# Row-halved, two-token-tile matmul order for the mixer's gate-row GEMMs in `gemm_b`

A Trainium2 kernel in Tile, reviewed for correctness before it was run.

## The reference

~~~python
import math
import jax, jax.numpy as jnp
from jax import lax
import numpy as np
D_MODEL = 1024
BATCH = 1
SEQ = 256
DEPTH = 2
CHUNK = 128
N_SGU_GROUPS = 8
SGU_WIDTH = D_MODEL
SGU_GROUP = SGU_WIDTH // N_SGU_GROUPS
DIFF_HEAD_DIM = 64
N_DIFF_HEADS = D_MODEL // (2 * DIFF_HEAD_DIM)
DIFF_QK_WIDTH = N_DIFF_HEADS * 2 * DIFF_HEAD_DIM
DIFF_V_WIDTH = N_DIFF_HEADS * 2 * DIFF_HEAD_DIM
Q_BLOCK = 128
ROPE_THETA = 10000.0
N_BRANCH = 2
IN_WIDTH = 2 * SGU_WIDTH + 2 * DIFF_QK_WIDTH + DIFF_V_WIDTH + N_BRANCH * D_MODEL
SPLITS = [SGU_WIDTH, 2 * SGU_WIDTH, 2 * SGU_WIDTH + DIFF_QK_WIDTH,
          2 * SGU_WIDTH + 2 * DIFF_QK_WIDTH,
          2 * SGU_WIDTH + 2 * DIFF_QK_WIDTH + DIFF_V_WIDTH]
D_FF = 2816
ALPHA = (2.0 * DEPTH) ** 0.25
BETA = (8.0 * DEPTH) ** -0.25
LN_EPS = 1e-5
kernel_name = "hybrid_sgu_diffattn_macaron_deepnorm"
def _lambda_init(layer):
    return 0.8 - 0.6 * math.exp(-0.3 * layer)
def _layernorm(x, g, b):
    xf = x.astype(jnp.float32)
    mu = jnp.mean(xf, axis=-1, keepdims=True)
    var = jnp.mean(jnp.square(xf - mu), axis=-1, keepdims=True)
    y = (xf - mu) * lax.rsqrt(var + LN_EPS)
    return (y * g.astype(jnp.float32) + b.astype(jnp.float32)).astype(x.dtype)
def _rmsnorm(x, g):
    xf = x.astype(jnp.float32)
    y = xf * lax.rsqrt(jnp.mean(jnp.square(xf), axis=-1, keepdims=True) + LN_EPS)
    return (y * g.astype(jnp.float32)).astype(x.dtype)
def _swiglu(x, w1, w3, w2):
    return (jax.nn.silu(x @ w1) * (x @ w3)) @ w2
def _rope(x, cos, sin):
    c = cos[None, :, None, None, :]
    s = sin[None, :, None, None, :]
    xf = x.astype(jnp.float32)
    x1, x2 = jnp.split(xf, 2, axis=-1)
    out = jnp.concatenate([x1 * c - x2 * s, x2 * c + x1 * s], axis=-1)
    return out.astype(x.dtype)
def _chunked_sgu(u, v, g, b, w_s, b_s):
    bsz, seq, _ = v.shape
    v = _layernorm(v, g, b)
    n_chunks = seq // CHUNK
    vb = v.reshape(bsz, n_chunks, CHUNK, N_SGU_GROUPS, SGU_GROUP)
    causal = jnp.tril(jnp.ones((CHUNK, CHUNK), dtype=bool))
    w = jnp.where(causal[None], w_s, jnp.zeros((), w_s.dtype))
    s = jnp.einsum('gtr,bnrgc->bntgc', w, vb) + b_s.T[None, None, :, :, None]
    return u * s.reshape(bsz, seq, SGU_WIDTH).astype(u.dtype)
def _diff_attention(q, k, v, lam):
    bsz, seq = q.shape[:2]
    n_blocks = seq // Q_BLOCK
    qb = q.reshape(bsz, n_blocks, Q_BLOCK, N_DIFF_HEADS, 2, DIFF_HEAD_DIM).swapaxes(0, 1)
    k_pos = jnp.arange(seq)
    scale = DIFF_HEAD_DIM ** -0.5
    neg = jnp.finfo(jnp.float32).min
    def one_block(args):
        q_blk, i = args
        s = jnp.einsum('bqhmd,bkhmd->bhmqk', q_blk, k).astype(jnp.float32) * scale
        q_pos = i * Q_BLOCK + jnp.arange(Q_BLOCK)
        mask = k_pos[None, :] <= q_pos[:, None]
        s = jnp.where(mask, s, neg)
        p = jax.nn.softmax(s, axis=-1)
        a = p[:, :, 0] - lam * p[:, :, 1]
        return jnp.einsum('bhqk,bkhe->bqhe', a.astype(v.dtype), v)
    out = lax.map(one_block, (qb, jnp.arange(n_blocks)))
    return out.swapaxes(0, 1).reshape(bsz, seq, N_DIFF_HEADS, 2 * DIFF_HEAD_DIM)
def _mixer(x, layer, w_in, gate_b, sgu_ln_g, sgu_ln_b, sgu_w, sgu_b, lam, diff_ln_g,
           w_branch, w_out, cos, sin):
    bsz, seq, _ = x.shape
    z = x @ w_in
    u, v, q, k, val, gates = jnp.split(z, SPLITS, axis=-1)
    u = jax.nn.gelu(u, approximate=False)
    v = jax.nn.gelu(v, approximate=False)
    h_a = _chunked_sgu(u, v, sgu_ln_g, sgu_ln_b, sgu_w, sgu_b)
    q = _rope(q.reshape(bsz, seq, N_DIFF_HEADS, 2, DIFF_HEAD_DIM), cos, sin)
    k = _rope(k.reshape(bsz, seq, N_DIFF_HEADS, 2, DIFF_HEAD_DIM), cos, sin)
    val = val.reshape(bsz, seq, N_DIFF_HEADS, 2 * DIFF_HEAD_DIM)
    lam_init = _lambda_init(layer)
    lf = lam.astype(jnp.float32)
    lam_full = (jnp.exp(jnp.sum(lf[0] * lf[1])) - jnp.exp(jnp.sum(lf[2] * lf[3]))
                + lam_init)
    o = _diff_attention(q, k, val, lam_full)
    o = _rmsnorm(o, diff_ln_g) * (1.0 - lam_init)
    h_b = o.reshape(bsz, seq, DIFF_V_WIDTH)
    g = jax.nn.sigmoid(gates.reshape(bsz, seq, N_BRANCH, D_MODEL) + gate_b)
    m = g[:, :, 0] * (h_a @ w_branch[0]) + g[:, :, 1] * (h_b @ w_branch[1])
    return m @ w_out
def setup_inputs(seed: int = 0) -> dict:
    key = jax.random.key(seed)
    ks = jax.random.split(key, 20)
    f32 = jnp.float32
    nrm = lambda k, shape, s: jax.random.normal(k, shape, f32) * s
    x = jax.random.normal(ks[0], (BATCH, SEQ, D_MODEL), f32)
    w_in = nrm(ks[1], (DEPTH, D_MODEL, IN_WIDTH), D_MODEL ** -0.5)
    gate_b = nrm(ks[2], (DEPTH, N_BRANCH, D_MODEL), 0.02)
    sgu_ln_g = 1.0 + nrm(ks[3], (DEPTH, SGU_WIDTH), 0.02)
    sgu_ln_b = nrm(ks[4], (DEPTH, SGU_WIDTH), 0.02)
    sgu_w = nrm(ks[5], (DEPTH, N_SGU_GROUPS, CHUNK, CHUNK), CHUNK ** -0.5)
    sgu_b = 1.0 + nrm(ks[6], (DEPTH, N_SGU_GROUPS, CHUNK), 0.02)
    lam = nrm(ks[7], (DEPTH, 4, DIFF_HEAD_DIM), 0.1)
    diff_ln_g = 1.0 + nrm(ks[8], (DEPTH, 2 * DIFF_HEAD_DIM), 0.02)
    w_branch = jnp.concatenate([
        nrm(ks[9], (DEPTH, 1, SGU_WIDTH, D_MODEL), BETA * SGU_WIDTH ** -0.5),
        nrm(ks[10], (DEPTH, 1, DIFF_V_WIDTH, D_MODEL), BETA * DIFF_V_WIDTH ** -0.5)], axis=1)
    w_out = nrm(ks[11], (DEPTH, D_MODEL, D_MODEL), BETA * D_MODEL ** -0.5)
    ffn_w1 = nrm(ks[12], (DEPTH, 2, D_MODEL, D_FF), D_MODEL ** -0.5)
    ffn_w3 = nrm(ks[13], (DEPTH, 2, D_MODEL, D_FF), D_MODEL ** -0.5)
    ffn_w2 = nrm(ks[14], (DEPTH, 2, D_FF, D_MODEL), BETA * D_FF ** -0.5)
    ln_g = 1.0 + nrm(ks[15], (DEPTH, 3, D_MODEL), 0.02)
    ln_b = nrm(ks[16], (DEPTH, 3, D_MODEL), 0.02)
    return {"x": x, "w_in": w_in, "gate_b": gate_b, "sgu_ln_g": sgu_ln_g,
            "sgu_ln_b": sgu_ln_b, "sgu_w": sgu_w, "sgu_b": sgu_b, "lam": lam,
            "diff_ln_g": diff_ln_g, "w_branch": w_branch, "w_out": w_out,
            "ffn_w1": ffn_w1, "ffn_w3": ffn_w3, "ffn_w2": ffn_w2,
            "ln_g": ln_g, "ln_b": ln_b}
def reference(x, w_in, gate_b, sgu_ln_g, sgu_ln_b, sgu_w, sgu_b, lam, diff_ln_g,
              w_branch, w_out, ffn_w1, ffn_w3, ffn_w2, ln_g, ln_b):
    seq = x.shape[1]
    pos = jnp.arange(seq, dtype=jnp.float32)
    inv_freq = ROPE_THETA ** (-jnp.arange(0, DIFF_HEAD_DIM, 2, dtype=jnp.float32) / DIFF_HEAD_DIM)
    ang = pos[:, None] * inv_freq[None, :]
    cos, sin = jnp.cos(ang), jnp.sin(ang)
    for l in range(DEPTH):
        h = _swiglu(x, ffn_w1[l, 0], ffn_w3[l, 0], ffn_w2[l, 0])
        x = _layernorm(ALPHA * x + 0.5 * h, ln_g[l, 0], ln_b[l, 0])
        h = _mixer(x, l, w_in[l], gate_b[l], sgu_ln_g[l], sgu_ln_b[l], sgu_w[l], sgu_b[l],
                   lam[l], diff_ln_g[l], w_branch[l], w_out[l], cos, sin)
        x = _layernorm(ALPHA * x + h, ln_g[l, 1], ln_b[l, 1])
        h = _swiglu(x, ffn_w1[l, 1], ffn_w3[l, 1], ffn_w2[l, 1])
        x = _layernorm(ALPHA * x + 0.5 * h, ln_g[l, 2], ln_b[l, 2])
    return x
_drawn_inputs = setup_inputs
def setup_inputs(seed=0):
    import zlib
    import numpy as np
    out = dict(_drawn_inputs(seed))
    spreads = {}
    factors = {'gate_b': 8.0,
     'sgu_ln_g': 161.768,
     'sgu_ln_b': 161.522,
     'sgu_b': 96.049,
     'lam': 3.78,
     'diff_ln_g': 33.259}
    for name, (base, spread) in spreads.items():
        noise = np.random.default_rng([zlib.crc32(name.encode()), seed]).standard_normal(out[name].shape)
        drawn = base * np.exp(spread * noise) if base else spread * noise
        out[name] = __import__('jax').numpy.asarray(drawn.astype(out[name].dtype))
    for name, factor in factors.items():
        out[name] = (out[name] * factor).astype(out[name].dtype)
    return out
~~~

## The kernel before

This version passed the check below.

Parts that the change does not touch are left out, as marked.

~~~python
import math
from contextlib import ExitStack, contextmanager, nullcontext
import numpy as np
import concourse.bass as bass
import concourse.tile as tile
from concourse import mybir
from concourse._compat import with_exitstack
from concourse.masks import make_causal_mask, make_identity
F32 = mybir.dt.float32
F32R = mybir.dt.float32r
BF16 = mybir.dt.bfloat16
I32 = mybir.dt.int32
U16 = mybir.dt.uint16
AF = mybir.ActivationFunctionType
ALU = mybir.AluOpType
AX = mybir.AxisListType
P = 128
D = 1024
T = 256
NT = T // P
KT = D // P
DEPTH = 2
DFF = 2816
FT = DFF // P
NB = 5
FB = 4 * NB
FA = FB - 4
HEADS = 8
HD = 64
GROUPS = 8
ALPHA = (2.0 * DEPTH) ** 0.25
EPS = 1e-5
CH = 2048
HC = CH // 2
NEG = -1e30
TAIL = 8
ROPE_THETA = 10000.0
STEP = 1000
WARM = 37
BIG = 3e38
RAW, HL = 4, 8
RSQRT_START = -554050368.0
# ... lines 43 to 45 left out
def trunk(ctx, tc, x, xT, w13a, w13b, w2, wb, wqk, wu, wg, wgr, wbr, wbrr, wo, gateb, gatebr, sgug, sgub, sguwT, sgubias, lam, diffg,
          lng, lnb, lngT, lnbT, cosT, sinT, out):
    nc = tc.nc
    V, A, G, PE = nc.vector, nc.scalar, nc.gpsimd, nc.tensor
    ctx.enter_context(tc.manual_schedule(engines={mybir.EngineType.PE}))
    const = ctx.enter_context(tc.tile_pool(name="const", bufs=1))
    raw_pool = ctx.enter_context(tc.tile_pool(name="raw", bufs=RAW))
    hi_pool = ctx.enter_context(tc.tile_pool(name="hi", bufs=HL))
    lo_pool = ctx.enter_context(tc.tile_pool(name="lo", bufs=HL))
    xs = ctx.enter_context(tc.tile_pool(name="xs", bufs=2))
    act = ctx.enter_context(tc.tile_pool(name="act", bufs=26))
    res = ctx.enter_context(tc.tile_pool(name="res", bufs=2))
    tmp = ctx.enter_context(tc.tile_pool(name="tmp", bufs=2))
    small = ctx.enter_context(tc.tile_pool(name="small", bufs=3))
    psum = ctx.enter_context(tc.tile_pool(name="psum", bufs=4, space=bass.MemoryType.PSUM))
# ... lines 61 to 64 left out
    def bank():
        return psum.tile([P, 512], F32, tag="main", name=name("bank"))
    def side_bank():
        return psum.tile([P, 512], F32, tag="side", name=name("sbank"))
    def slots(s, n, dtype=F32):
        return [act.tile([P, 512], dtype, tag="slot", name=name(s)) for _ in range((n + 1) // 2)]
# ... lines 71 to 76 left out
    def t512(s, n=3):
        return tmp.tile([P, 512], F32, tag="main", name=name(s), bufs=n)
    def s512(s, n=4):
        return tmp.tile([P, 512], F32, tag="side", name=name(s), bufs=n)
    def sm(s, n, dtype=F32, bufs=2):
        return small.tile([P, n], dtype, tag=f"{s}{n}", name=name(s), bufs=bufs)
# ... lines 83 to 94 left out
    tasks = []
    def beat(w):
        clock[0] += w
        for task in list(tasks):
# ... lines 99 to 112 left out
    latest, added, emptied, silu, turned_by, loaded, spread = [None, None], [None], [None], [None], [None], [None], [None]
    line = [None, None, False]
    def inline(eng, ins):
        if line[2]:
            line[eng is V] = ins
        return ins
    def behind(ins):
        return tc.issue_after(ins) if ins is not None else nullcontext()
    def fetch(src, width=CH, raw=None):
        step()
        if raw is None:
            raw = raw_pool.tile([P, CH], F32, tag="raw", name=name("raw"))
        for g in gate:
            g[0] -= 1
        while len(gate) > 1 and gate[1][0] < 0:
            gate.pop(0)
        with behind(gate[0][1] if gate and gate[0][0] < 0 else None):
            if isinstance(raw, list):
                for j, v in enumerate(raw):
                    loaded[0] = nc.sync.dma_start(v, src[:, j * HC : (j + 1) * HC]).ins
            else:
                loaded[0] = nc.sync.dma_start(raw[:, :width], src).ins
        return raw
    def stream(src, width=CH, sub=HC, lent=(), after=(None, None), pool=()):
# ... lines 137 to 139 left out
        for o in range(0, width, HC):
            eng = G if o // HC in pool else V
            if o // HC in lent:
                hi, lo = ([act.tile([P, 512], F32R, tag="slot", name=name(n)) for _ in range(2)] for n in ("lhi", "llo"))
                at = [(hi[j], lo[j]) for j in range(2)]
            else:
                hi = hi_pool.tile([P, HC], F32R, tag="hi", name=name("whi"))
                lo = lo_pool.tile([P, HC], F32R, tag="lo", name=name("wlo"))
                at = [(hi[:, p : p + sub], lo[:, p : p + sub]) for p in range(0, HC, sub)]
            for p, (h, w) in zip(range(0, HC, sub), at):
                r = raw[:, o + p : o + p + sub]
                with behind(first[0]), behind(line[0]):
# ... lines 152 to 169 left out
    def moved(src, out):
        return nc.sync.dma_start(out.bitcast(U16).rearrange("p (k t) -> p k t", t=P), src.bitcast(U16),
                                 transpose=True).ins
    def joined(src, out, eng):
        for w in range(2):
# ... lines 175 to 205 left out
    def rsqrt4(v, scale):
# ... lines 207 to 209 left out
        y = y.bitcast(F32)
        for e in (-26 / 27, -8 / 9, -2 / 3):
            a, z = sm("nwa", 4), sm("nwy", 4)
            G.tensor_tensor(out=a, in0=y, in1=y, op=ALU.mult)
            G.tensor_tensor(out=a, in0=a, in1=ve, op=ALU.mult)
            G.tensor_scalar(out=a, in0=a, scalar1=3.0 * 2.0 ** e, scalar2=None, op0=ALU.subtract)
            G.tensor_tensor(out=z, in0=a, in1=y, op=ALU.mult)
            y = z
        return y
    def three(ps, xh, xl, w_hi, w_lo, start, stop):
        for n, (w, xx) in enumerate([(w_hi, xh), (w_lo, xh), (w_hi, xl)]):
            PE.matmul(ps, xx, w, start=start and n == 0, stop=stop and n == 2)
    def gemm_a2(srcs, xc, zs, rs=lambda: s512("r"), scale=1.0):
        b, got = [], []
        for src in srcs:
            got += stream(src)
            for hi, _ in got[-2:]:
                b.append(bank())
                for k in range(KT):
                    PE.matmul(b[-1], hi[:, k * P : (k + 1) * P], xc(k), start=k == 0, stop=False)
                beat(0.65)
        for n, (_, lo) in enumerate(got):
            s = slice(n % 2 * T, (n % 2 + 1) * T)
            if n % 2 == 0:
                r, z = rs(), zs(n // 2)
            for k in range(KT):
                PE.matmul(b[n][:, :T], lo[:, k * P : (k + 1) * P], xc(k)[:, :T], start=False, stop=k == KT - 1)
            emptied[0] = A.activation(r[:, s], b[n][:, T:], AF.Copy, scale=scale).ins
            if scale == 1.0:
                a = V.tensor_tensor(out=z[:, s], in0=b[n][:, :T], in1=r[:, s], op=ALU.add)
            else:
                a = V.scalar_tensor_tensor(out=z[:, s], in0=b[n][:, :T], scalar=scale, in1=r[:, s], op0=ALU.mult,
                                           op1=ALU.add)
            added[0] = a.ins
            beat(0.35)
            if n % 2:
                yield n // 2, z
    def rows_b(ps, t, k0, piece, xh, xl, kts, c0=0, n=512, first=0):
        hi, lo = piece
        for j in range(2):
            k, o = k0 + j, j * 512 + c0
            wh, wl = (w[j][:, c0 : c0 + n] if isinstance(w, list) else w[:, o : o + n] for w in (hi, lo))
            three(ps[:, :n], xh(k)[:, t * P : (t + 1) * P], xl(k)[:, t * P : (t + 1) * P], wh, wl,
                  k == first, k == (first - 1) % kts)
        beat(n / 1024)
    def gemm_b(src, kts, xh, xl, done, tail=4, last=()):
        blocks = [[(bank(), c, n) for c, n in (last if t else ()) or ((0, 512),)] for t in range(NT)]
        held = []
        for c in range(0, kts, 4):
            nk = min(4, kts - c)
            for i, piece in enumerate(stream(src[:, c * 512 : (c + nk) * 512], nk * 512)):
                k = c + 2 * i
                if k >= kts - tail:
                    held.append((k, piece))
                    continue
                for t in range(NT):
                    for ps, o, n in blocks[t]:
                        rows_b(ps, t, k, piece, xh, xl, kts, o, n)
        for t in range(NT):
            for ps, o, n in blocks[t]:
                for k, piece in held:
                    rows_b(ps, t, k, piece, xh, xl, kts, o, n)
                done(t, ps[:, :n], o, n)
    def homes(pool, tag):
        return [pool.tile([P, HC], F32, tag=tag, name=name("home")) for _ in range(2)]
    def halved(v):
        return v if isinstance(v, list) else [v[:, o : o + HC] for o in range(0, CH, HC)]
    def gather(raw, more):
        step()
        for j, v in enumerate(halved(raw)):
            G.dma_start(v, more[:, j * HC : (j + 1) * HC], accum_op=ALU.add)
        return raw
    def plus(raw, more):
        for v, m in zip(halved(raw), halved(more)):
            with behind(line[1]):
                inline(V, V.tensor_tensor(out=v, in0=v, in1=m, op=ALU.add).ins)
        return raw
    def pieces(raw):
        out = []
        for v in halved(raw):
            hi = hi_pool.tile([P, HC], F32R, tag="hi", name=name("whi"))
            lo = lo_pool.tile([P, HC], F32R, tag="lo", name=name("wlo"))
            for eng, ins in zip((A, V), split(hi, lo, v, after=line[:2])):
                inline(eng, ins)
            out.append((hi, lo))
        return out
    def product(ps, x, w, start, stop):
        for k in range(4):
            hi, lo = (v[:, k % 2 * 512 : k % 2 * 512 + 512] for v in w[k // 2])
            for n, (y, o) in enumerate(((hi, 0), (lo, 0), (hi, 1))):
                PE.matmul(ps, x[o](k), y, start=start and k == n == 0, stop=stop and k == 3 and n == 2,
                          skip_group_check=True)
            beat(0.25)
    def gemm_seven(src, xh, xl, sums, ln, done):
        q = [[bank(), bank()], [side_bank(), bank()]]
        bx, bz = side_bank(), q[1][0]
        (w11, w21), (w12, w22) = ([s[:, o : o + CH] for o in (0, CH)] for s in src)
        def rest(c):
            for k in range(8, FT, 4):
                nk = min(4, FT - k)
                if c:
                    for j, piece in enumerate(stream(src[c][:, k * 512 : (k + nk) * 512], nk * 512)):
                        yield k + 2 * j, piece
                    continue
                raw = fetch(src[c][:, k * 512 : (k + nk) * 512], nk * 512)
                for o in range(0, nk * 512, HC):
                    yield k + o // 512, pieces([raw[:, o : o + HC]])[0]
        def rows(t, c, k0, piece, o=0, n=512):
            for j in range(2):
                k = k0 + j
                hi, lo = (w[:, j * 512 + o : j * 512 + o + n] for w in piece)
                for m, (y, x) in enumerate(((hi, xh), (lo, xh), (hi, xl))):
                    PE.matmul(q[c][t][:, :n] if o == 0 else more[:, :n], x(k, t), y,
                              start=k == 8 and m == 0 and (c, t) != (1, 0), stop=k == FT - 1 and m == 2, skip_group_check=True)
            beat(n / 1024)
        def block(t, k0):
            return tuple(lambda k, f=f: f(k0 + k, t) for f in (xh, xl))
        a11, a12, a22 = block(0, 0), block(0, 4), block(1, 4)
        first = rest(0)
        def between():
            k, piece = next(first)
            for t in range(NT):
                rows(t, 0, k, piece)
        r1 = fetch(w11)
        p1 = pieces(r1)
        r2 = fetch(w12, raw=homes(hi_pool, "hi"))
        product(bx, a11, p1, True, False)
        ln.fold(0, 0, bx, ALU.add, True)
        between()
        p2 = pieces(fetch(w21))
        plus(r1, r2)
        product(q[0][0], a12, p2, False, False)
        gather(r2, w22)
        r3 = fetch(w22, raw=homes(lo_pool, "lo"))
        between()
        product(bz, sums[0], pieces(r1), True, False)
        ln.fold(1, 1, bz, ALU.add, True)
        between()
        product(bx, sums[1], pieces(plus(r1, r3)), False, False)
        ln.fold(0, 1, bx, ALU.subtract, True)
        gather(r1, w21)
        between()
        product(bz, sums[3], pieces(r3), False, False)
        between()
        product(bx, sums[2], pieces(r2), False, False)
        ln.fold(1, 1, bx, ALU.subtract, False)
        between()
        between()
        product(bx, a22, pieces(r1), False, True)
        ln.fold(1, 0, bx, ALU.add, True)
        for t in range(NT):
            done(t, q[0][t], 0, 512)
        held = list(rest(1))
        line[:] = None, None, False
        cuts = ((0, 512),), (((0, 256), (256, 256)) if ln.last else ((0, 512),))
        for t in range(NT):
            for o, n in cuts[t]:
                more = bank() if o else None
                for k, piece in held:
                    rows(t, 1, k, piece, o, n)
                done(t, (more if o else q[1][t])[:, :n], 512 + o, n)
    def gemm_b2(srcs, xh, xl, done, norm=None, second=(0, 1), each=None):
        lent, after = [()] * 4, [(None, None)] * 4
        if norm:
            lent = [(0, 1), (0,), (), ()]
            after[1:3] = (None, None if norm.front == 1 else norm.ends[0]), [norm.ends[0]] * 2
        ps = [[bank() for _ in range(2)] for _ in range(NT)]
        got = [[None] * 4 for _ in range(2)]
        for t in range(NT):
            order = second if t else (0, 1)
            for c in order:
# ... lines 381 to 383 left out
                for m in range(2):
                    n = 2 * c + m
                    if t == 0:
                        got[m][2 * c : 2 * c + 2] = stream(srcs[m][:, c * CH : (c + 1) * CH], sub=512, lent=lent[n],
                                                           after=after[n], pool=(1,) if norm and norm.front == 1 and n == 1 else ())
                    for i in range(2 * c, 2 * c + 2):
                        rows_b(ps[t][m], t, 2 * i, got[m][i], xh, xl, KT, first=order[0] * KT // 2)
                    if each and c == order[1]:
                        each(t, m, ps[t][m])
            with behind(latest[0] if t == 0 else None):
                done(t, ps[t])
    def gemm_first(srcs, done):
        step()
        ps = [[bank() for _ in range(2)] for _ in range(NT)]
        raw = [[raw_pool.tile([P, CH], F32, tag="raw", name=name("raw")) for _ in range(2)] for _ in range(2)]
        for k0, nk in ((0, 1), (1, 1), (2, 1), (3, 1), (4, 2), (6, 2)):
            xr = x_tok[k0 // 4][:, k0 % 4 * T : (k0 % 4 + nk) * T]
            nc.sync.dma_start(xr, xT[:, k0 * T : (k0 + nk) * T])
            c, k = k0 // 4, k0 % 4
            if nk == 2 or k % 2 == 0:
                w = [[p.tile([P, HC], F32R, tag=n, name=name("w" + n)) for p, n in ((hi_pool, "hi"), (lo_pool, "lo"))]
                     for _ in range(2)]
            for m in range(2):
                (A if k0 + m == 0 else nc.sync).dma_start(raw[c][m][:, k * 512 : (k + nk) * 512],
                                                          srcs[m][:, k0 * 512 : (k0 + nk) * 512])
            x = x_cat[c][:, k : k + nk]
            ws = [[[v[:, (k + j) % 2 * 512 : (k + j) % 2 * 512 + 512] for v in w[m]] for m in range(2)]
                  for j in range(nk)]
            rs = [[raw[c][m][:, (k + j) * 512 : (k + j + 1) * 512] for m in range(2)] for j in range(nk)]
            if k0 == 0:
                V.tensor_copy(out=ws[0][0][0], in_=rs[0][0])
            split(x[:, :, :T], x[:, :, T:], xr.rearrange("p (k t) -> p k t", k=nk))
            for j in range(nk):
                for m in range(2):
                    if k0 + m == 0:
                        V.tensor_tensor(out=ws[0][0][1], in0=rs[0][0], in1=ws[0][0][0].bitcast(F32), op=ALU.subtract)
                    else:
                        split(*ws[j][m], rs[j][m])
            end = k0 + nk == KT
            for ts in ((0,), (1,)) if end else ((0, 1),):
                for j in range(nk):
                    for m in range(2):
                        hi, lo = ws[j][m]
                        for y, o in ((hi, 0), (hi, T), (lo, 0)):
                            for t in ts:
                                PE.matmul(ps[t][m], x[:, j, o + t * P : o + (t + 1) * P], y,
                                          start=k0 + j == 0 and o == 0 and y is hi,
                                          stop=k0 + j == KT - 1 and y is lo)
                        beat(0.25 * len(ts))
                if end:
                    done(ts[0], ps[ts[0]])
    warm = const.tile([P, P], BF16, name="warm")
    V.memset(warm, 0.0)
    A.activation(sm("first", 1), warm[:, :1], AF.Silu)
    b = side_bank()
    for _ in range(WARM):
        PE.matmul(b[:, :P], warm, warm, start=True, stop=True)
    x_cat = [xs.tile([P, 4, 512], F32R, tag="x", name=name("x")) for _ in range(2)]
    ident = const.tile([P, P], F32, name="ident")
    make_identity(nc, ident)
    mask = const.tile([P, T], F32, name="mask")
    cos_t = const.tile([P, T], F32, name="cos_t")
    sin_t = const.tile([P, T], F32, name="sin_t")
    dgs = const.tile([P, DEPTH], F32, name="dgs")
    gbh = const.tile([P, DEPTH, 2, KT], F32, name="gbh")
    ln_g, ln_b = (const.tile([P, DEPTH, 3, KT], F32, name=n) for n in ("ln_g", "ln_b"))
    neg_lam = []
    x_tok = [res.tile([P, D], F32, tag="y", name=name("xtok")) for _ in range(NT)]
    def setup(after):
# ... lines 453 to 469 left out
        ls = const.tile([P, DEPTH, 2], F32, name="ls")
# ... lines 471 to 473 left out
        for l in range(DEPTH):
            nl = const.tile([P, 1], F32, name=f"neg_lam{l}")
# ... lines 476 to 481 left out
    def bc_load(src, after):
        t = res.tile([P, D], F32, tag="bc", name=name("bc"), bufs=2)
# ... lines 484 to 486 left out
    class Norm:
        def __init__(self, l, i, scale, eps, after, last=False):
# ... lines 489 to 503 left out
            else:
                self.via = []
                self.x = [xs.tile([P, 4, 512], F32R, tag="x", name=name("x")) for _ in range(2)]
# ... lines 507 to 510 left out
        def fold(self, t, c, ps, op, first):
            y = self.y[t][:, c * 512 : (c + 1) * 512]
            V.scalar_tensor_tensor(out=y, in0=y, scalar=self.scale if first else 1.0, in1=ps, op0=ALU.mult, op1=op)
        def part(self, t, c, ps, folded=False):
            s = slice(c, c + ps.shape[1])
            with behind(self.xlo.get((0, 0)) if c else None):
# ... lines 517 to 638 left out
    def ffn(l, f, i, norm, last=False):
        xh, xl = parts(both)
        h_hi, h_lo = ([act.tile([P, 512], F32R, tag="slot", name=name(n)) for _ in range(FT // 2)] for n in ("hhi", "hlo"))
# ... lines 642 to 649 left out
        def front(n, wait):
            tiles = {}
            def gate_(t, ps):
                pool, tag = ((act, "val"), (res, "bc"))[n in (1, NB - 1)]
                p = pool.tile([P, D], F32, tag=tag, name=name("planes"), bufs=2).rearrange("p (w c) -> p w c", w=2)
                tiles[t] = p
                with behind(norm.xhi[1, 0] if norm and (n, t) == (0, 0) else None):
                    silu[0] = A.activation(p[:, 1], ps, AF.Silu).ins
            def done(t, ps):
                p = tiles[t]
                s = p[:, 1]
# ... lines 661 to 665 left out
        def both_done(n, wait):
            gate_, done = front(n, wait)
            def of(t, ps):
                gate_(t, ps[0])
# ... lines 670 to 684 left out
        def sums_of_h():
            h11, h21, h12, h22 = (held[v] for v in ((0, 0), (0, 1), (1, 0), (1, 1)))
            made = [[h_hi[1], h_lo[1]]] + [[slots("sum", 2, F32R)[0] for _ in range(2)] for _ in range(2)]
            made.append([tmp.tile([P, 512], F32R, tag="side", name=name("sum"), bufs=4) for _ in range(2)])
            yield from strassen_sums(sums, made, h11, h21, h12, h22, 1.5)
        def sums_of_x():
# ... lines 691 to 695 left out
            def home(tag):
                pool, n = {"main": (tmp, 3), "side": (tmp, 4), "slot": (act, 26)}[tag]
                return pool.tile([P, 512], F32R, tag=tag, name=name("xhs"), bufs=n)
# ... lines 699 to 768 left out
        else:
            gemm_b2(w13(0), xh, xl, both_done(0, (11.3, 8.3)), norm=norm)
            beside(sums_of_x(), 5)
        line[:] = None, None, True
        products, unit = seven(w13(3), x_sums), 0
        for n in (1, 2, NB - 1):
            ps = [[bank() for _ in range(2)] for _ in range(NT)]
            ready = front(n, (5.3, 6.3) if n < NB - 1 else (2, 3))
            for c in range(2):
                for m in range(2):
                    got = stream(w13(n)[m][:, c * CH : (c + 1) * CH])
                    for t in range(NT):
                        for j, piece in enumerate(got):
                            rows_b(ps[t][m], t, 4 * c + 2 * j, piece, xh, xl, KT)
                        if c:
                            ready[m](t, ps[t][m])
# ... lines 785 to 787 left out
        for j in range(FA, FT - 4, 2):
            for m, z in gemm_a2([w13a[l, f, j - FA + m] for m in range(2)], both, lambda m: t512("silu")):
# ... lines 790 to 792 left out
                split(*(v[-1][:, (j - FA + m) * T : (j - FA + m + 1) * T] for v in (h_hi, h_lo)), s)
        ln = Norm(l, i, 2.0 * ALPHA, 4.0 * EPS, s[:, :1], last)
        def done(t, p, c, n):
            ln.part(t, c, p, True)
            if c + n == D:
                ln.finish(t, 1.9)
        gemm_seven([w2[l, f, c] for c in range(2)], hh, hl, sums, ln, done)
        return ln.close()
    def mixer(l, i, norm):
        xh, xl = parts(both)
        V_, VAL_ = 0, 1
        val = [act.tile([P, 2, 512], F32, tag="val", name=name("val"), bufs=2) for _ in range(NT)]
        def got_val(t, ps):
            for h in range(2):
                with behind(norm.xhi[1, 0]):
                    A.activation(val[t][:, h], ps[h], AF.Copy)
        gemm_b2([wb[l, VAL_, 0], wb[l, VAL_, 1]], xh, xl, got_val, norm=norm)
        hb = slots("hb", 2 * KT, F32R)
        def rope(src, scale):
            (_, z), = gemm_a2([src], both, lambda m: slots("z", 2)[0], lambda: t512("r"), scale)
# ... lines 813 to 825 left out
        def attend(hp, qT, kT):
# ... lines 827 to 831 left out
            def scores(t):
                nk = (t + 1) * P
                banks = [side_bank() for _ in range(2)]
                for j in range(2):
                    for m in range(2):
                        PE.matmul(banks[m][:, j * nk : (j + 1) * nk], rows(qT, m, j, t * P, P), rows(kT, m, j, 0, nk),
                                  start=True, stop=True)
                return banks
            def exps(t, banks):
                nk = (t + 1) * P
                pp = []
                for m in range(2):
                    o = m * 4 + t * 2
                    p = s512("pp", 4)[:, : 2 * nk]
                    for j in range(2):
                        s, a = slice(j * nk, (j + 1) * nk), slice(o + j, o + j + 1)
                        V.tensor_tensor_reduce(out=p[:, s], in0=banks[m][:, s], in1=mask[:, T - nk :], scale=-1.0,
                                               scalar=BIG, op0=ALU.add, op1=ALU.min, accum_out=mx[:, a])
# ... lines 850 to 852 left out
            def less(t, pp, out):
                nk = (t + 1) * P
                for j in range(2):
                    s = slice(j * nk, (j + 1) * nk)
                    V.scalar_tensor_tensor(out=out[:, s], in0=pp[1][:, s], scalar=c4[:, t * 2 + j : t * 2 + j + 1],
                                            in1=pp[0][:, s], op0=ALU.mult, op1=ALU.add)
# ... lines 859 to 883 left out
            for j in range(2):
                h = hp * 2 + j
                v = [val[c][:, h // 4, (h % 4) * P : (h % 4 + 1) * P] for c in range(2)]
                PE.matmul(b[:, j * P : (j + 1) * P], aT0[:, j * P : (j + 1) * P], v[0], start=True, stop=True)
                for c in range(2):
                    PE.matmul(b[:, T + j * P : T + (j + 1) * P], aT1[:, (j * 2 + c) * P : (j * 2 + c + 1) * P],
                               v[c], start=c == 0, stop=c == 1)
            on = slots("on", 2)[0]
            A.activation(on, b, AF.Copy)
            ss, s2 = sm("ss", 4), sm("s2", 4)
            A.activation(s2, sums[:, :4], AF.Square, scale=(2 * HD * EPS) ** 0.5)
            for q in range(4):
                s = slice(q * P, (q + 1) * P)
                A.activation(d1[:, s], on[:, s], AF.Square, accum_out=ss[:, q : q + 1])
            yield 0.8
            with behind(turned_by[0]):
                G.tensor_tensor(out=ss, in0=s2, in1=ss, op=ALU.add)
            r = rsqrt4(ss, 1.0 / (2 * HD))
            yield 3.6 if hp < 3 else 2.6
            for q in range(4):
                s = slice(q * P, (q + 1) * P)
                with behind(emptied[0]):
                    A.activation(on[:, s], on[:, s], AF.Copy, scale=r[:, q : q + 1])
            yield 0.4
            onT = slots("onT", 2)[0]
            parted(on, onT)
            yield 3.4 if hp < 2 else 1.4
            moved(onT, on)
            yield 1.8
            with behind(added[0]):
                joined(on, onT, V)
            yield 0.3
            dl = dgs[:, l : l + 1]
            for j in range(2):
                hi, lo = (hb[hp * 2 + j][:, o : o + T].rearrange("p (t c) -> p t c", t=NT) for o in (0, T))
                f = onT.rearrange("p (t j c) -> p j t c", t=NT, j=2)[:, j]
                with behind(emptied[0]):
                    A.activation(hi, f, AF.Copy, scale=dl)
                with behind(added[0]):
                    V.scalar_tensor_tensor(out=lo, in0=f, scalar=dl, in1=hi.bitcast(F32), op0=ALU.mult,
                                            op1=ALU.subtract)
        for hp in range(HEADS // 2):
            qT = rope(wqk[l, hp, 0], HD ** -0.5)
            kT = rope(wqk[l, hp, 1], 1.0)
            beside(attend(hp, qT, kT), 4.5 + 2.1 * hp)
            if hp == 1:
                gbias = bc_load(gatebr[l], qT[:, :1])
        gates, grow = [], []
        def gate_rows(br):
            gr = [slots("gr", 2)[0] for _ in range(NT)]
            grow.append(gr)
            def done(t, ps, c, n):
                added[0] = V.tensor_tensor(out=gr[t], in0=ps, in1=gbias[:, br * 512 : (br + 1) * 512], op=ALU.add).ins
                emptied[0] = A.activation(gr[t], gr[t], AF.Tanh, scale=0.5).ins
            gemm_b(wgr[l, br, 0], KT, xh, xl, done, tail=TAIL)
        def gate_columns(br):
            gt = slots("gate", KT // 2)
            gates.append(gt)
            for c in range(KT // 4):
                (_, b), = gemm_a2([wg[l, br, c]], both, lambda m: t512("gz"), lambda: t512("r"))
                for n in range(2):
                    s, k = slice(n * T, (n + 1) * T), KT // 2 + c * 2 + n
                    A.activation(gt[c][:, s], b[:, s], AF.Tanh, scale=0.5, bias=gbh[:, l, br, k : k + 1])
        for br in range(2):
            gate_rows(br)
            gate_columns(br)
        g_bc, b_bc = (bc_load(v[l], gates[0][0][:, :1]) for v in (sgug, sgub))
        us = []
        def u_part(gps):
            for gp in gps:
                uu = slots("u", 2)[0]
                us.append(uu)
                (_, uu), = gemm_a2([wu[l, gp]], both, lambda m: uu)
                A.activation(uu, uu, AF.Gelu)
        u_part((0, 1))
        vg = [act.tile([P, 2, 512], F32, tag="val", name=name("vg"), bufs=2) for _ in range(NT)]
        vst = [sm("vst", 12, bufs=2) for _ in range(NT)]
        for h in range(2):
            def got_v(t, ps, c, n):
                A.activation(vg[t][:, h], ps, AF.Gelu)
                V.bn_stats(out=vst[t][:, h * 6 : h * 6 + 6], in_=vg[t][:, h])
            gemm_b(wb[l, V_, h], KT, xh, xl, got_v)
        def settle():
            for t in range(NT):
                mv = sm("mv", 2)
                V.bn_aggr(out=mv, in_=vst[t])
                r = rsqrt(mv[:, 1:2], EPS)
                for h in range(2):
                    s = slice(h * 512, h * 512 + 512)
                    V.scalar_tensor_tensor(out=vg[t][:, h], in0=vg[t][:, h], scalar=mv[:, 0:1], in1=g_bc[:, s],
                                            op0=ALU.subtract, op1=ALU.mult)
                    V.scalar_tensor_tensor(out=vg[t][:, h], in0=vg[t][:, h], scalar=r, in1=b_bc[:, s],
                                            op0=ALU.mult, op1=ALU.add)
                    yield 1
        wsT, bsb = slots("wsT", 4), slots("bsb", 4)
        for h in range(2):
            s = slice(h * 512, h * 512 + 512)
            with behind(spread[0]):
                G.dma_start(wsT[h], sguwT[l][:, s])
            G.affine_select(out=wsT[h], in_=wsT[h], compare_op=ALU.is_ge, fill=0.0, base=0,
                            pattern=[[0, GROUPS // 2], [1, P]], channel_multiplier=-1)
            G.dma_start(bsb[h], sgubias[l][s].partition_broadcast(P))
        ha = slots("ha", 2 * KT, F32R)
        def spatial(gp):
            b = side_bank()
            for j in range(2):
                g = gp * 2 + j
                s = slice((g % 4) * P, (g % 4 + 1) * P)
                for t in range(NT):
                    PE.matmul(b[:, j * T + t * P : j * T + (t + 1) * P], vg[t][:, g // 4, s], wsT[g // 4][:, s],
                               start=True, stop=True)
            s1 = s512("sgu", 4)
            bias = bsb[gp // 2][:, (gp % 2) * T : (gp % 2 + 1) * T].rearrange("p (j t) -> p j t", j=2)
            for t in range(NT):
                V.tensor_tensor(out=s1.rearrange("p (j n t) -> p j n t", j=2, n=2)[:, :, t],
                                 in0=b.rearrange("p (j n t) -> p j n t", j=2, n=2)[:, :, t], in1=bias, op=ALU.add)
# ... lines 1000 to 1008 left out
        m_hi, m_lo, turned_rows = [], [], [None, None]
        def branch_rows(br, h):
            def done(t, ps, c, n):
                g = grow[br][t]
                a = V.scalar_tensor_tensor(out=g, in0=g, scalar=1.0, in1=ps, op0=ALU.add, op1=ALU.mult)
                if br == 0:
                    a = V.tensor_tensor(out=g, in0=g, in1=grow[1][t], op=ALU.add)
                    beside(turned(t, g, grow[1][t]), 0)
                added[0] = a.ins
            gemm_b(wbrr[l, br, 0], KT, lambda k: h[k][:, :T], lambda k: h[k][:, T:], done, tail=8)
        def turned(t, g, p):
            if t == 0:
# ... lines 1021 to 1037 left out
            turned_rows[:] = a.ins, v.ins
        def branch_columns(br, h, groups):
            for cs in groups:
                for n, b in gemm_a2([wbr[l, br, c] for c in cs], lambda k: h[k], lambda m: t512("bz")):
                    g = gates[br][cs[n]]
                    V.scalar_tensor_tensor(out=g, in0=g, scalar=1.0, in1=b, op0=ALU.add, op1=ALU.mult)
                    yield cs[n], g
        branch_rows(1, hb)
        for _ in branch_columns(1, hb, ((0, 1),)):
            pass
        m_hi += slots("mhi", KT, F32R)
        m_lo += slots("mlo", KT, F32R)
        branch_rows(0, ha)
        for c, m in branch_columns(0, ha, ((0,), (1,))):
            V.tensor_tensor(out=m, in0=m, in1=gates[1][c], op=ALU.add)
            settled = split(m_hi[KT // 4 + c], m_lo[KT // 4 + c], m, after=turned_rows)
        ln = Norm(l, i, 2.0 * ALPHA, 4.0 * EPS, m[:, :1])
        gemm_b2([wo[l, 0], wo[l, 1]], view(m_hi), view(m_lo), lambda t, ps: ln.finish(t, 1.9), second=(1, 0),
# ... lines 1056 to 1058 left out
    for l in range(DEPTH):
        norm = ffn(l, 0, 0, norm)
        norm = mixer(l, 1, norm)
        norm = ffn(l, 1, 2, norm, last=l == DEPTH - 1)
_INS = ["x", "xT", "w13a", "w13b", "w2", "wb", "wqk", "wu", "wg", "wgr", "wbr", "wbrr", "wo", "gateb", "gatebr", "sgug",
        "sgub", "sguwT", "sgubias", "lam", "diffg", "lng", "lnb", "lngT", "lnbT", "cosT", "sinT"]
def _layout(i):
    c = np.ascontiguousarray
    L = DEPTH
    f = {k: np.asarray(v) for k, v in i.items()}
    x = f["x"].reshape(T, D)
    o = {"x": x, "xT": c(x.reshape(T, KT, P).transpose(2, 1, 0)).reshape(P, KT * T)}
    def cols(w):
        k, n = w.shape[-2:]
# ... lines 1073 to 1075 left out
    def pairs(w):
        w = cols(w)
        lead = w.shape[:-4]
        n = w.shape[-4]
        w = w.reshape(*lead, n // 2, 2, P, KT, P)
        a = w.ndim
        return c(w.transpose(*range(a - 4), a - 3, a - 4, a - 2, a - 1)).reshape(*lead, n // 2, P, CH)
# ... lines 1083 to 1098 left out
    o["wg"] = np.stack([pairs(w[..., 512:]) for w in (ga, gb)], axis=1)
    o["wgr"] = np.stack([halves(w[..., :512]) for w in (ga, gb)], axis=1)
    o["wbr"] = pairs(f["w_branch"][..., 512:])
    o["wbrr"] = halves(f["w_branch"][..., :512])
    o["gatebr"] = c(f["gate_b"].reshape(L, 2, D)[..., :512]).reshape(L, D)
    o["wo"] = halves(f["w_out"])
    o["gateb"] = c(f["gate_b"].reshape(L, 2, KT, P).transpose(3, 0, 1, 2))
    o["sgug"], o["sgub"] = f["sgu_ln_g"], f["sgu_ln_b"]
    o["sguwT"] = c(f["sgu_w"].transpose(0, 3, 1, 2)).reshape(L, P, GROUPS * P)
# ... lines 1108 to 1117 left out
    for k, a, b in (("cosT", cs, cs), ("sinT", -sn, sn)):
        o[k] = c(np.tile(np.stack([a, b], axis=1).reshape(HD, T), (2, 1)))
    return o
def kernel(**inputs):
# ... lines 1122 to 1126 left out
    for n in _INS:
        a = np.ascontiguousarray(arrays[n])
        feed[f"in_{n}"] = a
        args.append(nc.dram_tensor(f"in_{n}", a.shape, mybir.dt.from_np(a.dtype), kind="ExternalInput").ap())
    out = nc.dram_tensor("out_x", (T, D), F32, kind="ExternalOutput").ap()
# ... lines 1132 to 1136 left out
~~~

## The change

The gate-row products keep all their weight pieces until the end, so both token tiles can be worked on together. The new `rows_halved` splits the 128-row contraction into two 64-row halves and issues the two token tiles as neighbours on opposite halves of the PE array, each into its own PSUM bank, so that the two can overlap. A second pass swaps the halves to complete each sum. The last K-tile runs at full height between the two passes and separates them. Only `gate_rows` opts in, through `side=True`.

~~~diff
--- before.py
+++ after.py
@@ -251,9 +251,9 @@
             wh, wl = (w[j][:, c0 : c0 + n] if isinstance(w, list) else w[:, o : o + n] for w in (hi, lo))
             three(ps[:, :n], xh(k)[:, t * P : (t + 1) * P], xl(k)[:, t * P : (t + 1) * P], wh, wl,
                   k == first, k == (first - 1) % kts)
         beat(n / 1024)
-    def gemm_b(src, kts, xh, xl, done, tail=4, last=()):
+    def gemm_b(src, kts, xh, xl, done, tail=4, last=(), side=False):
         blocks = [[(bank(), c, n) for c, n in (last if t else ()) or ((0, 512),)] for t in range(NT)]
         held = []
         for c in range(0, kts, 4):
             nk = min(4, kts - c)
@@ -264,13 +264,39 @@
                     continue
                 for t in range(NT):
                     for ps, o, n in blocks[t]:
                         rows_b(ps, t, k, piece, xh, xl, kts, o, n)
+        if side and not last:
+            rows_halved([blocks[t][0][0] for t in range(NT)], held, xh, xl)
+            for t in range(NT):
+                done(t, blocks[t][0][0], 0, 512)
+            return
         for t in range(NT):
             for ps, o, n in blocks[t]:
                 for k, piece in held:
                     rows_b(ps, t, k, piece, xh, xl, kts, o, n)
                 done(t, ps[:, :n], o, n)
+    def rows_halved(ps, held, xh, xl):
+        up, down = slice(0, P // 2), slice(P // 2, P)
+        todo = [(k0 + j, [w[:, j * 512 : (j + 1) * 512] for w in piece]) for k0, piece in held for j in range(2)]
+        def operands(k, w, t):
+            h, l = (x(k)[:, t * P : (t + 1) * P] for x in (xh, xl))
+            return (h, w[0]), (h, w[1]), (l, w[0])
+        for swap in range(2):
+            for n, (k, w) in enumerate(todo[:-1]):
+                for i, ops in enumerate(zip(*(operands(k, w, t) for t in range(NT)))):
+                    for t in ((1, 0) if swap else (0, 1)):
+                        r = (up, down)[t ^ swap]
+                        x, y = ops[t]
+                        PE.matmul(ps[t], x[r], y[r], start=not swap and n == i == 0,
+                                  stop=bool(swap) and n == len(todo) - 2 and i == 2, skip_group_check=True)
+                beat(0.25)
+            if not swap:
+                k, w = todo[-1]
+                for t in range(NT):
+                    for x, y in operands(k, w, t):
+                        PE.matmul(ps[t], x, y, start=False, stop=False, skip_group_check=True)
+                    beat(0.25)
     def homes(pool, tag):
         return [pool.tile([P, HC], F32, tag=tag, name=name("home")) for _ in range(2)]
     def halved(v):
         return v if isinstance(v, list) else [v[:, o : o + HC] for o in range(0, CH, HC)]
@@ -934,9 +960,9 @@
             grow.append(gr)
             def done(t, ps, c, n):
                 added[0] = V.tensor_tensor(out=gr[t], in0=ps, in1=gbias[:, br * 512 : (br + 1) * 512], op=ALU.add).ins
                 emptied[0] = A.activation(gr[t], gr[t], AF.Tanh, scale=0.5).ins
-            gemm_b(wgr[l, br, 0], KT, xh, xl, done, tail=TAIL)
+            gemm_b(wgr[l, br, 0], KT, xh, xl, done, tail=TAIL, side=True)
         def gate_columns(br):
             gt = slots("gate", KT // 2)
             gates.append(gt)
             for c in range(KT // 4):
~~~

## The check

The check is the build for the chip, then a run in the instruction-level simulator with its race detector on. The run must end, and the outputs must be finite and agree with the reference within bounds. The ways it can end:

A. it passes
B. a data race: two accesses to the same memory (SBUF, PSUM or DRAM) that nothing orders, a PSUM bank conflict among them
C. a semaphore race: a wait that different increments can meet, or an increment or clear that is not ordered with a wait and can change what the wait sees
D. deadlock or hang: instructions wait on each other for ever, whether the build finds the cycle, the simulator stops, or the run times out
E. NaN or inf turns up in an output or on the way
F. wrong values: finite, but they differ from the reference by more than the check allows
G. a read of memory that was never written or still holds another tile's data, or an access out of bounds
H. the build refuses the kernel: no space, an operand or instruction that the hardware rules do not allow, or a check of the builder such as low-precision accumulation
I. the chip stops the program with an error

## The review, before the run

**Which path runs.** `gate_rows` passes `tail=TAIL` (8) with `kts=KT` (8), so `k >= kts - tail` holds for k = 0, 2, 4 and 6. All four pieces go to `held`, and nothing reaches a bank before `rows_halved`. `todo` therefore has 8 entries, and a `start` inside `rows_halved` is right. `last` is empty, so `side and not last` is true. The other `gemm_b` callers leave `side` false.

**Coverage of the sum.** For swap 0, `(up, down)[t ^ swap]` gives t=0 rows 0–63 and t=1 rows 64–127. For swap 1, t=1 gets rows 0–63 and t=0 rows 64–127. K-tiles 0–6 thus get both halves for both t, and K-tile 7 gets one full pass. `operands` yields hi·hi, hi·lo and lo·hi, the same terms as `three`. Per bank that is 21 + 3 + 21 = 45 matmuls. No term is dropped or doubled; only the fp32 order of addition changes.

**Flags.** `start=not swap and n == i == 0` does not depend on t, so each bank gets exactly one start, on its first write. `stop` falls on n = 6 = `len(todo) - 2`, i = 2 of the second pass, once per bank. The middle matmuls use `start=False` and accumulate. `start` clears a whole bank, but the two tiles use separate banks, so neither clears the other's sum.

**PSUM collision between row tiles (least trusted place).** The Trainium skill's PSUM page says that writes from different row tiles into one bank and quadrant at the same time raise a collision.
- In swap 0 the upper half writes only `ps[0]` and the lower half only `ps[1]`.
- In swap 1 the roles are exchanged.
- The change of role is dangerous: lower rows then write `ps[0]`, which upper rows wrote before.
- Between the passes stand three full-height matmuls into `ps[0]` and three into `ps[1]`. They occupy both row halves, so they cannot overlap either pass.
- The reversed order `(1, 0)` puts upper rows into `ps[1]` directly after a full matmul into `ps[1]`, with shared rows. `ps[0]` was last written five matmuls before its first lower-half write.
- Matmuls that `beat` injects from `attend` go to other tiles' banks. They cannot remove the separator, because the PE order is manual.

**Readers of the banks.** `done(t, ...)` is traced after all matmuls, and Tile orders the Vector add behind the last write of each bank. Two main banks of four are live, as before. Passing the bare tile is fine; `gemm_a2` and `gemm_first` do the same.

**Weight pieces and slots.** Four pieces are held out of `HL` = 8, as before; they are now released during swap 1. The first `gr` tile is first written later than before and the second no earlier, so peak use of the 26 act slots likely does not rise here. `added[0]` and `emptied[0]` are refreshed later, but always name instructions already traced, so no backward edge arises.

**Beats.** Before: 4 pieces × 2 tiles × 0.5 = 4.0. After: 7 × 0.25 + 2 × 0.25 + 7 × 0.25 = 4.0. Side tasks advance by the same total, in finer steps.

**Operand legality.** Both operands take the same `r`, with start partitions 0 and 64, which the TensorE page permits as row tiles. M is 128 and N is 512 fp32, exactly one bank. `scores` appears to use 64-row slices already, since `HD` is 64, though the dtype there is not visible. A builder restriction on F32R at half height is the remaining doubt. A slice-only index is already used in `sgubias[l][s]`. `skip_group_check` is used elsewhere. The pieces are plain tiles, because `stream` runs with its default `lent=()`.

**Uninitialised reads.** Each bank is written over all 128 partitions and 512 columns from its first matmul, since splitting K does not shrink the output.

Chances: A 0.81, B 0.07, C 0.01, D 0.03, E 0.005, F 0.02, G 0.01, H 0.04, I 0.005.

Forecast: A.

## The result

The version failed with a data race.

~~~text
PsumBankConflict: PSUM bank conflict (core 0): PE WRITE(bank_481_2495) and the earlier PE WRITE(bank_481_2495) both use PSUM bank 4, partitions 0-31, and nothing orders them: the earlier instruction is PE instruction #1272 and engine PE is only synchronized with PE instructions through #1190. PSUM collision: two Tensor Engine matmuls from different row tiles (stationary operands at SBUF partitions 64 and 0, tiling mode 64x128) write the same PSUM bank quadrant (partitions 0-127 and 0-127) without ordering. The PE array runs different row tiles of one tiling mode concurrently; on trn2 this is NRT error 1004 (PSUM_COLLISION) at 4 or more fp32 columns per matmul and silently wrong sums at 1-2 columns. Order the two with a semaphore wait, or put them on different banks. (neuron-cc's scheduler fences such pairs, in a pass concourse does not run; Tile serializes the accesses to each PSUM bank.)
Prior Instruction I-2557 :  PE Matmult out=[dt.float32@bank_481_2495_set:[[512, 128], [1, 512]]] in=[dt.float32r@whi_490_2512_set+65536:[[1024, 64], [1, 512]], dt.float32r@x_216_1213_set+132480:[[2048, 64], [1, 128]]] start_tensor_calc=False stop_tensor_calc=False tile_size=(64, 128) tile_position=(64, 0) 
Current Instruction I-2573 :  PE Matmult out=[dt.float32@bank_481_2495_set:[[512, 128], [1, 512]]] in=[dt.float32r@whi_483_2498_set:[[1024, 64], [1, 512]], dt.float32r@x_215_1212_set+128:[[2048, 64], [1, 128]]] start_tensor_calc=False stop_tensor_calc=False tile_size=(64, 128) tile_position=(0, 0) 
~~~

## The repair

A later version passed the same check. Against the failing version:

~~~diff
--- before.py
+++ after.py
@@ -246,62 +246,50 @@
                 yield n // 2, z
     def rows_b(ps, t, k0, piece, xh, xl, kts, c0=0, n=512, first=0):
         hi, lo = piece
         for j in range(2):
             k, o = k0 + j, j * 512 + c0
             wh, wl = (w[j][:, c0 : c0 + n] if isinstance(w, list) else w[:, o : o + n] for w in (hi, lo))
             three(ps[:, :n], xh(k)[:, t * P : (t + 1) * P], xl(k)[:, t * P : (t + 1) * P], wh, wl,
                   k == first, k == (first - 1) % kts)
         beat(n / 1024)
-    def gemm_b(src, kts, xh, xl, done, tail=4, last=(), side=False):
+    def gemm_b(src, kts, xh, xl, done, tail=4, last=()):
         blocks = [[(bank(), c, n) for c, n in (last if t else ()) or ((0, 512),)] for t in range(NT)]
         held = []
         for c in range(0, kts, 4):
             nk = min(4, kts - c)
             for i, piece in enumerate(stream(src[:, c * 512 : (c + nk) * 512], nk * 512)):
                 k = c + 2 * i
                 if k >= kts - tail:
                     held.append((k, piece))
                     continue
                 for t in range(NT):
                     for ps, o, n in blocks[t]:
                         rows_b(ps, t, k, piece, xh, xl, kts, o, n)
-        if side and not last:
-            rows_halved([blocks[t][0][0] for t in range(NT)], held, xh, xl)
-            for t in range(NT):
-                done(t, blocks[t][0][0], 0, 512)
-            return
         for t in range(NT):
             for ps, o, n in blocks[t]:
                 for k, piece in held:
                     rows_b(ps, t, k, piece, xh, xl, kts, o, n)
                 done(t, ps[:, :n], o, n)
-    def rows_halved(ps, held, xh, xl):
-        up, down = slice(0, P // 2), slice(P // 2, P)
-        todo = [(k0 + j, [w[:, j * 512 : (j + 1) * 512] for w in piece]) for k0, piece in held for j in range(2)]
-        def operands(k, w, t):
-            h, l = (x(k)[:, t * P : (t + 1) * P] for x in (xh, xl))
-            return (h, w[0]), (h, w[1]), (l, w[0])
-        for swap in range(2):
-            for n, (k, w) in enumerate(todo[:-1]):
-                for i, ops in enumerate(zip(*(operands(k, w, t) for t in range(NT)))):
-                    for t in ((1, 0) if swap else (0, 1)):
-                        r = (up, down)[t ^ swap]
-                        x, y = ops[t]
-                        PE.matmul(ps[t], x[r], y[r], start=not swap and n == i == 0,
-                                  stop=bool(swap) and n == len(todo) - 2 and i == 2, skip_group_check=True)
-                beat(0.25)
-            if not swap:
-                k, w = todo[-1]
-                for t in range(NT):
-                    for x, y in operands(k, w, t):
-                        PE.matmul(ps[t], x, y, start=False, stop=False, skip_group_check=True)
-                    beat(0.25)
+    def gemm_halves(src, xh, xl, done):
+        ps = [[bank() for _ in range(2)] for _ in range(NT)]
+        held = [piece for c in range(0, KT, 4) for piece in stream(src[:, c * 512 : (c + 4) * 512])]
+        for t in range(NT):
+            for n, (hi, lo) in enumerate(held):
+                for j in range(2):
+                    k, s = 2 * n + j, slice(j * 512, (j + 1) * 512)
+                    xs_ = [x(k)[:, t * P : (t + 1) * P] for x in (xh, xl)]
+                    for m, (w, x) in enumerate(((hi, xs_[0]), (lo, xs_[0]), (hi, xs_[1]))):
+                        for half, b in enumerate(ps[t]):
+                            r = slice(half * P // 2, (half + 1) * P // 2)
+                            PE.matmul(b, x[r], w[r, s], start=k == m == 0, stop=k == KT - 1 and m == 2)
+                beat(0.5)
+            done(t, ps[t])
     def homes(pool, tag):
         return [pool.tile([P, HC], F32, tag=tag, name=name("home")) for _ in range(2)]
     def halved(v):
         return v if isinstance(v, list) else [v[:, o : o + HC] for o in range(0, CH, HC)]
     def gather(raw, more):
         step()
         for j, v in enumerate(halved(raw)):
             G.dma_start(v, more[:, j * HC : (j + 1) * HC], accum_op=ALU.add)
         return raw
@@ -952,22 +940,23 @@
             qT = rope(wqk[l, hp, 0], HD ** -0.5)
             kT = rope(wqk[l, hp, 1], 1.0)
             beside(attend(hp, qT, kT), 4.5 + 2.1 * hp)
             if hp == 1:
                 gbias = bc_load(gatebr[l], qT[:, :1])
         gates, grow = [], []
         def gate_rows(br):
             gr = [slots("gr", 2)[0] for _ in range(NT)]
             grow.append(gr)
-            def done(t, ps, c, n):
-                added[0] = V.tensor_tensor(out=gr[t], in0=ps, in1=gbias[:, br * 512 : (br + 1) * 512], op=ALU.add).ins
+            def done(t, ps):
+                V.tensor_tensor(out=gr[t], in0=ps[0], in1=gbias[:, br * 512 : (br + 1) * 512], op=ALU.add)
+                added[0] = V.tensor_tensor(out=gr[t], in0=gr[t], in1=ps[1], op=ALU.add).ins
                 emptied[0] = A.activation(gr[t], gr[t], AF.Tanh, scale=0.5).ins
-            gemm_b(wgr[l, br, 0], KT, xh, xl, done, tail=TAIL, side=True)
+            gemm_halves(wgr[l, br, 0], xh, xl, done)
         def gate_columns(br):
             gt = slots("gate", KT // 2)
             gates.append(gt)
             for c in range(KT // 4):
                 (_, b), = gemm_a2([wg[l, br, c]], both, lambda m: t512("gz"), lambda: t512("r"))
                 for n in range(2):
                     s, k = slice(n * T, (n + 1) * T), KT // 2 + c * 2 + n
                     A.activation(gt[c][:, s], b[:, s], AF.Tanh, scale=0.5, bias=gbh[:, l, br, k : k + 1])
         for br in range(2):
~~~

## Which parts matter

Each of these was run through the same check:

- only the part of the repair at lines 268 to 272 (from `if side and not last:`) of the failing version: passed the check

## Why

**The pair in the message.** Both operand lists can be decoded. An x tile has 4 × 512 = 2048 elements per row, and `gemm_first` puts the high part in `[:T]` and the low part in `[T:]` of each 512. The lines that build `xh` and `xl` for the mixer are left out, so the same layout is assumed for them here.

- Earlier write: `x_216_1213_set+132480` is 64 × 2048 + 1408, that is partition 64 and column 2 × 512 + 256 + 128. This is the low part of token tile 1 in the third block of the second x tile, K-tile 6. The weight offset, 65536 = 64 × 1024, is partition 64 and column 0, which fits `(l, w[0])` for an even K-tile.
- Current write: `x_215_1212_set+128` is partition 0, column 128. This is the high part of token tile 1, K-tile 0, with weights at offset 0.

So the earlier matmul is the last of swap 0 (n = 6, i = 2, t = 1, rows `down`). The current one is the first of swap 1 (n = 0, i = 0, t = 1, rows `up`). `bank_481_2495` is `ps[1]`.

**The cause.** `r = (up, down)[t ^ swap]` changes the row half that feeds a bank, while `PE.matmul(ps[t], x[r], y[r], ...)` keeps the bank. Each bank receives one half in swap 0 and the other in swap 1. Within one pass the neighbours go to different banks, so the clash arises only at the change of pass.

From `rows_halved`, six full-height matmuls lie between the two: three into `ps[0]`, three into `ps[1]`. They add no semaphore wait for an earlier PE instruction. The tool says PE is synchronized with PE only through #1190, while the earlier write is #1272. It wants a wait or different banks, and does not take the full-height matmuls or PE program order as either. `ps[0]` has the same pattern with the halves exchanged; the run stopped before showing it.

**The repair.** The run of parts decides. Removing only the block from `if side and not last:` passed. `side=True` is then accepted and ignored, `rows_halved` is never called, and the held pieces go through `rows_b` at full height. No bank in these products then gets writes from two row tiles. That removes the condition itself rather than hiding it, at the price of the half-height order.

The rest of the repair is not needed to pass. Deleting `rows_halved` and the `side` parameter is cleanup once the call is gone. `gemm_halves` keeps the half-height idea in a safe form: `for half, b in enumerate(ps[t])` ties the upper half to one bank and the lower half to another for the whole sum, at four main banks instead of two. The second `V.tensor_tensor` in `done` joins the two partial sums and is needed only with `gemm_halves`.

**Not settled.** The message does not name the layer or the `br` trip. The instruction numbers leave room for side-task matmuls from `beat` in between. Tile placed no wait here, although the message says it serializes accesses to each PSUM bank. Keeping `rows_halved` with a semaphore wait between the passes is not run.

## On a chip

Not settled. The Trainium skill's PSUM page says that overlapping writes from different row tiles of one tiling mode into one bank and quadrant raise error 1004 at 4 or more fp32 columns, and these write 512. Six full-height matmuls lie between the flagged pair and may well keep them apart in time, but no page or run shown says that they do, so the checker's objection is all that is proven.

## The review in hindsight

The review put its least trust in the right place and even named the later write of the flagged pair: upper rows into `ps[1]` at the start of swap 1, a bank that it had listed as written by the lower half in swap 0. The step that the check did not accept was "They occupy both row halves, so they cannot overlap either pass." It took a full-height matmul as a fence between row tiles. Whether it is one on the array is open, as said above; the race detector did not count it as an ordering, and no page says that it replaces synchronization.

The cited PSUM page points the other way: it quotes AWS that software must ensure synchronization between row tiles that share a bank. The question to ask was which semaphore wait lies between the last matmul of swap 0 and the first of swap 1. Apart from what side tasks issue through `beat`, `rows_halved` issues nothing but PE matmuls, and no other engine touches `ps[t]` before `done`. With no wait to point at, the suspicion was not closed, and 0.07 for B was too low.

"the PE order is manual" was a fair reason for the six matmuls to stay in place, and the run did not contradict it, but issue order on one engine was not the ordering that the check asked for.

The sum coverage, flags and beat totals were not contradicted by the run.

## What to carry to other kernels

When a change splits the contraction into row tiles, list for each PSUM bank which row halves write it before it is read. If two different halves write one bank and quadrant in one tiling mode, look for a wait or an explicit drain between them; in the run above, PE program order and intervening full-height matmuls did not count as either. The half-height form that passed here gives each row half its own bank for the whole sum and joins the two banks on the Vector engine in two instructions, each with one PSUM input.
